# A change to a kernel

A Trainium2 kernel in Tile. Each change is traced through the code before it is run; then its result is given, and at the end why.

## The inputs

From the reference program:

~~~python
D_MODEL = 2048
BATCH = 1
SEQ = 256
DEPTH = 1
MEM_LEN = 256
HEAD_DIM = 128
MOBA_HEADS = 8
MOBA_BLOCK = 256
MOBA_TOPK = 3
MOBA_Q_CHUNK = 16
DIL_CONFIGS = ((128, 1), (512, 4), (2048, 16))
DIL_HEADS_PER_GROUP = 4
MEM_HEADS = 4
MEM_HEAD_DIM = 256
ROPE_THETA = 10000.0
RMS_EPS = 1e-6
NEG = -1e30
N_BRANCH = 3
W_A = MOBA_HEADS * HEAD_DIM
W_B_QKV = len(DIL_CONFIGS) * DIL_HEADS_PER_GROUP * HEAD_DIM
W_B_OUT = DIL_HEADS_PER_GROUP * HEAD_DIM
W_M = MEM_HEADS * MEM_HEAD_DIM
IN_SPLITS = (W_A, W_A, W_A, W_A, W_B_QKV, W_B_QKV, W_B_QKV, W_B_OUT, W_M, W_M, N_BRANCH * D_MODEL)
IN_WIDTH = sum(IN_SPLITS)
D_MIX = D_MODEL
D_LRU = D_MIX // 2
D_RET = D_MIX - D_LRU
LRU_BLOCKS = 8
LRU_BLOCK_W = D_LRU // LRU_BLOCKS
CONV_W = 4
LRU_C = 8.0
RET_HEADS = 8
RET_HD = D_RET // RET_HEADS
CHUNK = 128
ROPE_BASE = 10000.0
D_FF = ((8 * D_MODEL + 3 * 256 - 1) // (3 * 256)) * 256
EPS = 1e-6
D_IN = 2 * D_LRU + 4 * D_RET
_drawn_inputs = setup_inputs
def setup_inputs(seed=0):
    out = dict(first_inputs(seed))
    for name, value in second_inputs(seed + 1).items():
        if name != "x":
            out[name + "_2"] = value
    return out
def setup_inputs(seed=0):
    import zlib
    import numpy as np
    out = dict(_drawn_inputs(seed))
    spreads = {}
    factors = {'norm_in_g': 4.155,
     'norm_mem_g': 8.0,
     'ln1_w_2': 2.993,
     'conv_b_2': 9.186,
     'gate_a_b_2': 64.0,
     'gate_x_b_2': 64.0,
     'ret_gn_w_2': 6.805,
     'ln2_w_2': 3.998,
     'final_norm_w_2': 7.622}
    for name, (base, spread) in spreads.items():
        noise = np.random.default_rng([zlib.crc32(name.encode()), seed]).standard_normal(out[name].shape)
        drawn = base * np.exp(spread * noise) if base else spread * noise
        out[name] = __import__('jax').numpy.asarray(drawn.astype(out[name].dtype))
    for name, factor in factors.items():
        out[name] = (out[name] * factor).astype(out[name].dtype)
    return out
~~~

## The kernel

This version passes the check below. Parts that the changes do not touch are left out, as marked.

~~~python
from collections import deque
from contextlib import ExitStack
import numpy as np
import concourse.bass as bass
import concourse.tile as tile
from concourse import mybir
from concourse._compat import with_exitstack
F32 = mybir.dt.float32
F32R = mybir.dt.float32r
AF = mybir.ActivationFunctionType
ALU = mybir.AluOpType
AX = mybir.AxisListType
P = 128
S = 256
D = 2048
NT = 2
KD = D // P
NCH = 4
EPS = 1e-6
DFF = 5632
NSLOT = 27
STEPS = {
    "lx": "DDSSDDDD",
    "mg": "DDSSDDDD",
    "lu": "DDSDDDDD",
    "y2": "DDSSDDDD",
    "u2": "DDSSSDDD",
    "ff": "DDSSDDDD",
    "ff3": "DDSSDD",
}
PC = {}
_o = 0
for _n, _w in (("gmem", 16), ("gin", 16), ("gfin", 16), ("ln1", 16), ("ln2", 16), ("convw", 32),
               ("convb", 8), ("ba", 8), ("bx", 8), ("lam", 8), ("gn", 8)):
    PC[_n] = (_o, _w)
    _o += _w
NPAR = _o
CC = {}
_o = 0
for _n, _w in (("ident", 128), ("mask", 768), ("cos", 128), ("sin", 128)):
    CC[_n] = (_o, _w)
    _o += _w
NCONST = _o
@with_exitstack
def two_blocks(ctx: ExitStack, tc: tile.TileContext, x, xT, mem, memT, w_in, w_mem_kv, w_proj_a,
               w_proj_b, w_proj_m, w_out, w_in2, gaw, gxw, w_out2, w_gate, w_up, w_down,
               params, gfin_row, wfin_row, consts, decay, out):
    nc = tc.nc
    cp = ctx.enter_context(tc.tile_pool(name="cp", bufs=1))
    wp = ctx.enter_context(tc.tile_pool(name="wp", bufs=4))
    sp = ctx.enter_context(tc.tile_pool(name="sp", bufs=NSLOT))
    tp = ctx.enter_context(tc.tile_pool(name="tp", bufs=2))
    pp = ctx.enter_context(tc.tile_pool(name="pp", bufs=8, space=bass.MemoryType.PSUM))
    V = nc.vector
    A = nc.scalar
    def slot(shape, name, dt=F32):
        return sp.tile(shape, dt, tag="s4", name=name)
    def w512(name, shape=(P, 512)):
        return tp.tile(list(shape), F32, tag="w512", name=name, bufs=8)
    def small(shape, name, bufs=2):
        return tp.tile(shape, F32, tag=name, name=name, bufs=bufs)
    def f32(ap):
        return ap.bitcast(F32)
    def bank(name, shape=(P, 512)):
        return pp.tile(list(shape), F32, tag="ps", name=name)
    urgent = deque()
    queue = deque()
    done = set()
    def later(key, *pieces, q=queue):
        for i, p in enumerate(pieces):
            q.append((key if i == len(pieces) - 1 else None, p))
    def soon(key, *pieces):
        later(key, *pieces, q=urgent)
    def pause():
        pass
    def issue():
        key, piece = (urgent or queue).popleft()
        piece()
        if key is not None:
            done.add(key)
    def need(key):
        while key not in done:
            issue()
    par = cp.tile([P, NPAR], F32, name="par")
    nc.sync.dma_start(par, params)
    cst = cp.tile([P, NCONST], F32, name="cst")
# ... lines 87 to 91 left out
    mhalf = cp.tile([P, 8], F32, name="mhalf")
    V.memset(mhalf, -0.5)
    def pc(name, i=0, n=1):
        o = PC[name][0] + i
        return par[:, o:o + n]
    class Lhs:
        def __init__(self, kinds=""):
            self.kinds = kinds
            self.chunks = []
            self.sums = {}
        def add(self, name):
            hi = slot([P, 4, S], name + "h", F32R)
            lo = slot([P, 4, S], name + "l", F32R)
            c = len(self.chunks)
            for i in (2 * c, 2 * c + 1):
                if self.kinds[i:i + 1] == "S":
                    self.sums[i] = slot([P, 2, 4, P], f"{name}x", F32R)
            key = f"{name}#{len(done)}#{len(queue)}#{len(urgent)}#{len(self.chunks)}"
            self.chunks.append((hi, lo, key))
            return self.chunks[-1]
        def __call__(self, kt):
            hi, lo, key = self.chunks[kt // 4]
            need(key)
            return hi[:, kt % 4], lo[:, kt % 4]
        def put(self, i, src, gains=None, gain=None):
            hi, lo, _ = self.chunks[i // 2]
            d = slice(2 * (i % 2), 2 * (i % 2) + 2)
            if i not in self.sums:
                if gains is None:
                    split(flat(hi[:, d]), flat(lo[:, d]), src, gain)
                else:
                    for k in range(2):
                        split(hi[:, d][:, k], lo[:, d][:, k], src[:, k * S:(k + 1) * S], gains[:, k:k + 1])
                return
            a = tp.tile([P, 8, P], F32, tag="pt", name="fa")
            if gains is None:
                A.activation(flat(a[:, 0:4]), src, AF.Copy, scale=1.0 if gain is None else gain)
            else:
                for k in range(2):
                    A.activation(flat(a[:, 2 * k:2 * k + 2]), src[:, k * S:(k + 1) * S], AF.Copy, scale=gains[:, k:k + 1])
            for o, i0, i1 in ((4, 1, 3), (5, 0, 4), (6, 2, 5), (7, 1, 0)):
                V.tensor_tensor(out=a[:, o], in0=a[:, i0], in1=a[:, i1], op=ALU.subtract)
            split(flat(hi[:, d]), flat(lo[:, d]), flat(a[:, 0:4]))
            split(flat(self.sums[i][:, 0]), flat(self.sums[i][:, 1]), flat(a[:, 4:8]))
    def gemm(name, w, r0, nk, col0, lhs, fine=False, tail=False, rate=1):
        ps = [bank(name) for _ in range(NT)]
        n_tail = 8 if tail else 0
        held = []
        def products(kt, t, hi, lo):
            xh, xl = lhs(kt)
            c = slice(t * P, (t + 1) * P)
            nc.tensor.matmul(ps[t], xh[:, c], hi, start=(kt == 0), stop=False)
            nc.tensor.matmul(ps[t], xh[:, c], lo, start=False, stop=False)
            nc.tensor.matmul(ps[t], xl[:, c], hi, start=False, stop=(kt == nk - 1))
        for g in range(0, nk, 4):
            n4 = min(4, nk - g)
            raw = wp.tile([P, 4, 512], F32, tag="raw", name="raw", bufs=3)
            cuts = (0, 1, 2, 4) if fine and g == 0 else (0, n4)
            if fine and g:
                lhs(g)
            for a, b in zip(cuts, cuts[1:]):
                if fine and g == 0:
                    lhs.fetch(0, a, b)
                nc.sync.dma_start(
                    raw[:, a:b],
                    w[r0 + (g + a) * P:r0 + (g + b) * P, col0:col0 + 512].rearrange("(k p) n -> p k n", p=P))
            for h in range(0, n4, 2):
                hi = wp.tile([P, 2, 512], F32R, tag="hi", name="hi")
                lo = wp.tile([P, 2, 512], F32R, tag="lo", name="lo")
                cuts = (0, 1, 2) if fine and g + h == 0 else (0, 2)
                for a, b in zip(cuts, cuts[1:]):
                    A.activation(hi[:, a:b], raw[:, h + a:h + b], AF.Copy)
                    V.tensor_tensor(out=lo[:, a:b], in0=raw[:, h + a:h + b], in1=f32(hi[:, a:b]), op=ALU.subtract)
                for k in range(2):
                    kt = g + h + k
                    if kt >= nk - n_tail:
                        held.append((kt, hi[:, k], lo[:, k]))
                        continue
                    for t in range(NT):
                        products(kt, t, hi[:, k], lo[:, k])
                for _ in range(rate):
                    if urgent or queue:
                        issue()
        for t in range(NT):
            for kt, hi, lo in held:
                products(kt, t, hi, lo)
        return ps
    def pair_gemm(name, wa, ca, wb, cb, lhs, r0=0):
        kinds = lhs.kinds
        n = len(kinds)
        s0, s1 = kinds.index("S"), kinds.rindex("S")
        assert 0 < s0 and s1 < n - 1 and set(kinds[s0:s1 + 1]) == {"S"}
        n_d, n_s = 2 * (n - (s1 + 1 - s0)), s1 + 1 - s0
        starts = {b: (0, n_s) for b in "167"} | {b: (0, n_d + n_s) for b in "234"}
        starts["5"] = 0, 2 * s0, 2 * s0 + n_s, n_d + n_s
        ps, count = {}, {}
        def product(b, xh, xl, hi, lo):
            if b not in ps:
                ps[b] = bank(name + b)
                count[b] = 0
            first = count[b] in starts[b]
            count[b] += 1
            ends = count[b] in starts[b]
            nc.tensor.matmul(ps[b], xh, hi, start=first, stop=False)
            nc.tensor.matmul(ps[b], xh, lo, start=False, stop=False)
            nc.tensor.matmul(ps[b], xl, hi, start=False, stop=ends)
        def parts(src, m=2):
            hi = wp.tile([P, 2, 512], F32R, tag="hi", name="hi")
            lo = wp.tile([P, 2, 512], F32R, tag="lo", name="lo")
            split(hi[:, 0:m], lo[:, 0:m], src)
            return hi, lo
        def side():
            if urgent or queue:
                issue()
        p1, e, v, y = [None] * 4
        for i, kind in enumerate(kinds):
            raw = wp.tile([P, 4, 512], F32, tag="raw", name="raw", bufs=3)
            for j, (wt, c) in enumerate(((wa, ca), (wb, cb))):
                nc.sync.dma_start(raw[:, 2 * j:2 * j + 2], wt[r0 + i * 256:r0 + (i + 1) * 256,
                                                              c:c + 512].rearrange("(k p) n -> p k n", p=P))
            lhs(2 * i)
            xh, xl, _ = lhs.chunks[i // 2]
            k0 = 2 * (i % 2)
            def x(t, k):
                c = slice(t * P, (t + 1) * P)
                return xh[:, k0 + k, c], xl[:, k0 + k, c]
            if kind == "S":
                sums = lhs.sums[i]
                form = {"1": x(0, 0), "2": x(0, 1), "4": x(1, 1)}
                for m, b in enumerate("5637"):
                    form[b] = sums[:, 0, m], sums[:, 1, m]
                t13 = tp.tile([P, 2, 512], F32, tag="prob", name="t13")
                t24 = tp.tile([P, 2, 512], F32, tag="pt", name="t24")
                V.tensor_tensor(out=t13, in0=raw[:, 2:3].to_broadcast([P, 2, 512]), in1=raw[:, 0::3], op=ALU.add)
                V.tensor_tensor(out=t24[:, 0], in0=t13[:, 0], in1=raw[:, 3], op=ALU.add)
                V.tensor_tensor(out=t24[:, 1], in0=t24[:, 0], in1=raw[:, 1], op=ALU.add)
                for src, banks in ((raw[:, 0:2], "12"), (t13, "57"), (t24, "64"), (raw[:, 3:4], "3")):
                    hi, lo = parts(src, len(banks))
                    for m, b in enumerate(banks):
                        product(b, *form[b], hi[:, m], lo[:, m])
                    if banks in ("57", "3"):
                        side()
            else:
                for j, banks in enumerate(("24", "35")):
                    hi, lo = parts(raw[:, 2 * j:2 * j + 2])
                    order = [(b, k) for k in range(2) for b in banks]
                    if i in (s0 - 1, s1 + 1, n - 1):
                        order.sort(key=lambda o: banks.index(o[0]))
                    for b, k in order:
                        product(b, *x(banks.index(b), k), hi[:, k], lo[:, k])
                    side()
            if i == s0 - 1:
                e = w512("ee")
                A.activation(e, ps["5"], AF.Copy)
            if i == s1:
                p1, v, y, z = w512("p1"), w512("vv"), w512("yy"), w512("zz")
                A.activation(p1, ps["1"], AF.Copy)
                V.tensor_tensor(out=v, in0=ps["6"], in1=p1, op=ALU.subtract)
                V.tensor_tensor(out=y, in0=ps["5"], in1=v, op=ALU.add)
                V.tensor_tensor(out=v, in0=ps["7"], in1=v, op=ALU.add)
                V.tensor_tensor(out=z, in0=ps["7"], in1=y, op=ALU.add)
                V.tensor_tensor(out=e, in0=e, in1=z, op=ALU.add)
        V.tensor_tensor(out=p1, in0=ps["2"], in1=p1, op=ALU.add)
        V.tensor_tensor(out=v, in0=ps["4"], in1=v, op=ALU.subtract)
        V.tensor_tensor(out=y, in0=ps["3"], in1=y, op=ALU.add)
        V.tensor_tensor(out=e, in0=ps["5"], in1=e, op=ALU.add)
        return (p1, v), (y, e)
    def square_sum(src, acc):
        junk = w512("junk")
        A.activation(junk, src, AF.Square, accum_out=acc)
    def rstd_from(ss, name, r=None):
        n = ss.shape[1]
        v = small([P, n], name + "v", 1)
        V.reduce_sum(v, ss, axis=AX.X)
        V.tensor_scalar(out=v, in0=v, scalar1=1.0 / D, scalar2=EPS, op0=ALU.mult, op1=ALU.add)
        if r is None:
            r = cp.tile([P, n], F32, name=name)
        nc.gpsimd.tensor_tensor(out=r, in0=v, in1=mhalf[:, 0:n], op=ALU.pow)
        return r
    def half_of(r, name):
        h = cp.tile([P, NT], F32, name=name)
        V.tensor_scalar(out=h, in0=r, scalar1=0.5, scalar2=None, op0=ALU.mult)
        return h
    def split(hi, lo, src, gain=None):
        if gain is None:
            A.activation(hi, src, AF.Copy)
            V.tensor_tensor(out=lo, in0=src, in1=f32(hi), op=ALU.subtract)
        else:
            A.activation(hi, src, AF.Copy, scale=gain)
            V.scalar_tensor_tensor(out=lo, in0=src, scalar=gain, in1=f32(hi), op0=ALU.mult, op1=ALU.subtract)
    def flat(ap):
        return ap.rearrange("p k s -> p (k s)")
    def transposed(name, blocks):
        ps = bank(name)
        for i, b in enumerate(blocks):
            nc.tensor.transpose(ps[:, i * P:(i + 1) * P], b, ident)
        return ps
    def next_lhs(lhs, name, src, gains=None, gain=None):
        hi, lo, key = lhs.add(name)
        i = 2 * (len(lhs.chunks) - 1)
        def piece(k2):
            ty = transposed("trm", [src[:, t, (2 * k2 + k) * P:(2 * k2 + k + 1) * P]
                                    for k in range(2) for t in range(NT)])
            lhs.put(i + k2, ty, None if gains is None else gains[:, 2 * k2:2 * k2 + 2], gain)
        soon(key, lambda: piece(0), lambda: piece(1))
    def load_T(src, gname, nm, apart=False, kinds=""):
        lhs = Lhs(kinds)
        raws = {}
        def fetch(c, a=0, b=4):
            if c not in raws:
                raws[c] = slot([P, 4, S], nm + "raw")
            nc.sync.dma_start(raws[c][:, a:b],
                              src[c * 512 + a * P:c * 512 + b * P].rearrange("(k p) s -> p k s", p=P))
        lhs.fetch = fetch
        for c in range(NCH):
            hi, lo, key = lhs.add(f"{nm}{c}")
            def piece(c=c, hi=hi, lo=lo):
                if c or not apart:
                    fetch(c)
                for h in range(2):
                    lhs.put(2 * c + h, flat(raws[c][:, 2 * h:2 * h + 2]), pc(gname, 4 * c + 2 * h, 2))
            later(key, piece)
        return lhs
    def token_stats(src, nm, key, r, hr):
        ss = small([P, NT, NCH], nm + "ss", 1)
        def piece(c):
            t_ = slot([P, NT, 512], nm + "tok")
            nc.sync.dma_start(t_, src.rearrange("(t p) d -> p t d", p=P)[:, :, c * 512:(c + 1) * 512])
            for t in range(NT):
                square_sum(t_[:, t], ss[:, t, c:c + 1])
        def last():
            rstd_from(ss, nm + "r", r)
            if hr is not None:
                V.tensor_scalar(out=hr, in0=r, scalar1=0.5, scalar2=None, op0=ALU.mult)
        later(key, *[lambda c=c: piece(c) for c in range(NCH)], last)
    def evac_T(ps, r, dst):
        for t in range(NT):
            tmp = w512("ev")
            A.activation(tmp, ps[t], AF.Copy, scale=r[:, t:t + 1])
            def piece(t=t, tmp=tmp):
                tr = transposed("trq", [tmp[:, i * P:(i + 1) * P] for i in range(4)])
                A.activation(dst[:, :, t * P:(t + 1) * P], tr.rearrange("p (k c) -> p k c", k=4), AF.Copy)
            soon(None, piece)
    def evac_v(ps, r, name):
        dst = slot([P, NT, 512], name)
        for t in range(NT):
            A.activation(dst[:, t], ps[t], AF.Copy, scale=r[:, t:t + 1])
        return dst
    def evac_silu(ps, hr, name):
        dst = slot([P, NT, 512], name)
        for t in range(NT):
            th = w512("th")
            A.activation(th, ps[t], AF.Tanh, scale=hr[:, t:t + 1])
            V.scalar_tensor_tensor(out=dst[:, t], in0=th, scalar=1.0, in1=ps[t], op0=ALU.add, op1=ALU.mult)
        return dst
    def rope_tables(r, nm):
        cs = cp.tile([P, NT, 64], F32, name=nm + "c", tag="ropec")
        sn = cp.tile([P, NT, 2, 64], F32, name=nm + "s", tag="ropes")
        for t in range(NT):
            V.tensor_scalar(out=cs[:, t], in0=cosT[:, t], scalar1=r[:, t:t + 1], scalar2=None, op0=ALU.mult)
            V.tensor_scalar(out=sn[:, t, 1], in0=sinT[:, t], scalar1=r[:, t:t + 1], scalar2=None, op0=ALU.mult)
            V.tensor_scalar(out=sn[:, t, 0], in0=sn[:, t, 1], scalar1=-1.0, scalar2=None, op0=ALU.mult)
        return cs, sn
    def evac_rope(ps, tables, name):
        cs, sn = tables
        dst = slot([P, 4, S], name)
        for t in range(NT):
            src = ps[t].rearrange("p (h e d) -> p h e d", h=4, e=2)
            a = w512("ra", (P, 4, 2, 64))
            b = w512("rb", (P, 4, 2, 64))
            ct = cs[:, t].unsqueeze(1).unsqueeze(1).to_broadcast([P, 4, 2, 64])
            st = [sn[:, t, i].unsqueeze(1).to_broadcast([P, 4, 64]) for i in range(2)]
            V.tensor_tensor(out=a, in0=src, in1=ct, op=ALU.mult)
            V.tensor_tensor(out=b[:, :, 0], in0=src[:, :, 1], in1=st[0], op=ALU.mult)
            V.tensor_tensor(out=b[:, :, 1], in0=src[:, :, 0], in1=st[1], op=ALU.mult)
            V.tensor_tensor(out=a, in0=a, in1=b, op=ALU.add)
            def piece(t=t, a=a):
                tr = transposed("trq", [a[:, i].rearrange("p e d -> p (e d)") for i in range(4)])
                A.activation(dst[:, :, t * P:(t + 1) * P], tr.rearrange("p (k c) -> p k c", k=4), AF.Copy)
            soon(None, piece)
        return dst
    def prob_tile(name):
        return tp.tile([P, 768], F32, tag="prob", name=name)
    def pt_tile(name):
        return tp.tile([P, 768], F32, tag="pt", name=name)
    def inverse(l, hr, shape, name):
        rl = small(shape, name)
        V.reciprocal(rl, l)
        if len(shape) == 2:
            V.tensor_tensor(out=rl, in0=rl, in1=hr, op=ALU.mult)
        else:
            V.tensor_tensor(out=rl, in0=rl, in1=hr.unsqueeze(1).to_broadcast(shape), op=ALU.mult)
        return rl
    r_mem = cp.tile([P, NT], F32, name="r_mem")
    r_x = cp.tile([P, NT], F32, name="r_x")
    hr_x = cp.tile([P, NT], F32, name="hr_x")
# ... lines 388 to 397 left out
    lx = load_T(xT, "gin", "hn", kinds=STEPS["lx"])
# ... lines 399 to 401 left out
    for c, ps in enumerate(pair_gemm("qm", w_in, 9216, w_in, 9728, lx)):
# ... lines 403 to 405 left out
    for ps in pair_gemm("zm", w_in, 10240, w_in, 10752, lx):
        zm.append(evac_silu(ps, hr_x, "zm"))
    tabs = rope_tables(r_x, "rx")
    def mem_attention(lhs, c):
        scale = 256.0 ** -0.5
        hi, lo, key = lhs.add(f"ym{c}")
        st = {}
        def scores(i):
# ... lines 414 to 423 left out
            if i == 0:
                st["pr"] = tp.tile([P, 2, NT, S], F32, tag="prob", name="probm")
# ... lines 426 to 429 left out
        def turn(i):
            pr = st["pr"]
            tr = transposed("trp", [pr[:, i, t, m * P:(m + 1) * P] for m in range(2) for t in range(NT)])
            pt = pt_tile("ptm")
            A.activation(pt[:, 0:512], tr, AF.Copy)
            st["pt"] = pt
# ... lines 436 to 447 left out
        def finish(i):
            y = st["y"]
            ty = transposed("trm", [y[:, t, k * P:(k + 1) * P] for k in range(2) for t in range(NT)])
            d = slice(2 * i, 2 * i + 2)
            split(flat(hi[:, d]), flat(lo[:, d]), ty)
# ... lines 453 to 467 left out
    def causal_attention(hi, lo, c, hp, key):
        scale = 128.0 ** -0.5
        st = {}
        def scores(i):
# ... lines 472 to 483 left out
            if i == 0:
                st["l"] = small([P, 2, NT], "l")
                st["pr"] = prob_tile("proba")
                st["pt"] = pt_tile("pta")
            for t, (b, e) in enumerate(((0, P), (P, 3 * P))):
                A.activation(st["pr"][:, i * 384 + b:i * 384 + e], sc[:, b:e], AF.Exp, scale=scale,
                             bias=nb[:, t:t + 1], accum_out=st["l"][:, i, t:t + 1])
            if i:
                st["rl"] = inverse(st["l"], hr_x, [P, 2, NT], "rl")
        def turn(i):
            pr, pt = st["pr"], st["pt"]
            tr = transposed("trp", [pr[:, i * 384 + b * P:i * 384 + (b + 1) * P] for b in range(3)])
            A.activation(pt[:, i * 384:(i + 1) * 384], tr[:, 0:384], AF.Copy)
        def values():
            pt, rl = st["pt"], st["rl"]
            o = bank("oa", (P, 2, NT, P))
            for i in range(2):
                hc = slice((2 * hp + i) * P, (2 * hp + i + 1) * P)
                pb = pt[:, i * 384:(i + 1) * 384]
                nc.tensor.matmul(o[:, i, 0], pb[:, 0:P], va[c][:, 0, hc], start=True, stop=True)
                nc.tensor.matmul(o[:, i, 1], pb[:, P:2 * P], va[c][:, 0, hc], start=True, stop=False)
                nc.tensor.matmul(o[:, i, 1], pb[:, 2 * P:3 * P], va[c][:, 1, hc], start=False, stop=True)
            y = w512("ya", (P, 2, NT, P))
            for i in range(2):
                h = 2 * hp + i
# ... lines 509 to 512 left out
        def finish():
            y = st["y"]
            ty = transposed("trm", [y[:, i, t] for i in range(2) for t in range(NT)])
            d = slice(2 * hp, 2 * hp + 2)
            split(flat(hi[:, d]), flat(lo[:, d]), ty)
        later(key, lambda: scores(0), lambda: scores(1), lambda: turn(0), lambda: turn(1), values, finish)
    ya = Lhs()
    for c in range(2):
        hi, lo, key = ya.add(f"ya{c}")
        for hp in range(2):
            causal_attention(hi, lo, c, hp, key if hp else None)
    merged = [slot([P, NT, 512], f"mg{c}") for c in range(NCH)]
    def gate_pair(gcol, c):
        ths = []
        col = 11264 + gcol * D + c * 512
        for ps in pair_gemm("gate", w_in, col, w_in, col + 512, lx):
            th = slot([P, NT, 512], "thg")
            for t in range(NT):
                A.activation(th[:, t], ps[t], AF.Tanh, scale=hr_x[:, t:t + 1])
            ths.append(th)
        return ths
    def project(c, th, w_proj, nk, lhs, first=False):
        pp = gemm("proj", w_proj, 0, nk, c * 512, lhs)
        for t in range(NT):
            if first:
                V.scalar_tensor_tensor(out=merged[c][:, t], in0=th[:, t], scalar=1.0, in1=pp[t],
                                       op0=ALU.add, op1=ALU.mult)
            else:
                tmp = w512("br")
                V.scalar_tensor_tensor(out=tmp, in0=th[:, t], scalar=1.0, in1=pp[t],
                                       op0=ALU.add, op1=ALU.mult)
                V.tensor_tensor(out=merged[c][:, t], in0=merged[c][:, t], in1=tmp, op=ALU.add)
    for g, w_proj, nk, lhs in ((2, w_proj_m, 8, ym), (0, w_proj_a, 8, ya)):
        for c in (0, 2):
            for i, th in enumerate(gate_pair(g, c)):
                project(c + i, th, w_proj, nk, lhs, g == 2)
    qb, kb, vb = [], [], []
    def bcol(n, g):
        return 4096 + 1536 * n + g * 512
    def rope_b(ps, name):
        return evac_rope(ps, tabs, name)
    def v_b(ps, name):
        return evac_v(ps, r_x, name)
    def z_b(ps, name):
        return evac_silu(ps, hr_x, name)
    into = {0: (qb, rope_b, "qbT"), 1: (kb, rope_b, "kbT"), 2: (vb, v_b, "vb"), 3: ([], z_b, "zb")}
    for one, two in (((0, 0), (2, 0)), ((1, 0), (2, 1)), ((0, 1), (2, 2)), ((1, 1), (3, 0)), ((0, 2), (1, 2))):
        for (n, g), ps in zip((one, two), pair_gemm("b", w_in, bcol(*one), w_in, bcol(*two), lx)):
            to, evac, name = into[n]
            to.append(evac(ps, name))
    zb, = into[3][0]
    def dilated_attention(hi, lo, j, key):
        scale = 128.0 ** -0.5
        st = {}
        pts = [None, None]
        def scores(t):
            if t == 0:
                st["l"] = small([P, NT], "lb")
            b = 1 - t
            pr = prob_tile("probb")
            for k in range(t + 1):
                d = k + 1 - t
                sc = bank("scb")
                for g in range(3):
                    nc.tensor.matmul(sc[:, g * P:(g + 1) * P], qb[g][:, j, t * P:(t + 1) * P],
                                     kb[g][:, j, k * P:(k + 1) * P], start=True, stop=True)
                V.tensor_tensor(out=pr[:, d * 384:(d + 1) * 384], in0=sc[:, 0:384], in1=mask[:, d], op=ALU.add)
            mx = small([P, 1], "mxb")
            V.reduce_max(mx, pr[:, b * 384:768], axis=AX.X)
            nb = small([P, 1], "nbb")
            V.tensor_scalar(out=nb, in0=mx, scalar1=-scale, scalar2=None, op0=ALU.mult)
            A.activation(pr[:, b * 384:768], pr[:, b * 384:768], AF.Exp, scale=scale, bias=nb,
                         accum_out=st["l"][:, t:t + 1])
            st["pr"] = pr
            pts[t] = pt_tile("ptb")
        def turn(t, d):
            pr, pt = st["pr"], pts[t]
            tr = transposed("trp", [pr[:, d * 384 + g * P:d * 384 + (g + 1) * P] for g in range(3)])
            A.activation(pt[:, d * 384:(d + 1) * 384], tr[:, 0:384], AF.Copy)
        def values():
            rl = inverse(st["l"], hr_x, [P, NT], "rlb")
            o = bank("ob")
            for t in range(NT):
                mm = [(k + 1 - t, g, k) for k in range(t + 1) for g in range(3)]
                for n, (d, g, k) in enumerate(mm):
                    nc.tensor.matmul(o[:, t * P:(t + 1) * P], pts[t][:, d * 384 + g * P:d * 384 + (g + 1) * P],
                                     vb[g][:, k, j * P:(j + 1) * P], start=(n == 0), stop=(n == len(mm) - 1))
            y = w512("yb", (P, NT, 256))
            for t in range(NT):
                V.scalar_tensor_tensor(out=y[:, t, 0:P], in0=o[:, t * P:(t + 1) * P], scalar=rl[:, t:t + 1],
                                       in1=zb[:, t, j * P:(j + 1) * P], op0=ALU.mult, op1=ALU.mult)
            st["y"] = y
        def finish():
            y = st["y"]
            ty = transposed("trm", [y[:, t, 0:P] for t in range(NT)])
            split(hi[:, j], lo[:, j], ty[:, 0:S])
        later(key, lambda: scores(0), lambda: turn(0, 1), lambda: scores(1), lambda: turn(1, 0),
              lambda: turn(1, 1), values, finish)
    yb = Lhs()
    hi, lo, key = yb.add("yb")
    for j in range(4):
        dilated_attention(hi, lo, j, key if j == 3 else None)
    ths = gate_pair(1, 0) + gate_pair(1, 2)
    mg = Lhs(STEPS["mg"])
    for c in range(NCH):
        project(c, ths[c], w_proj_b, 4, yb)
        next_lhs(mg, f"mgT{c}", merged[c], gain=0.5)
    gg = cp.tile([P, 16], F32, name="gg")
    V.tensor_tensor(out=gg, in0=pc("gfin", 0, 16), in1=pc("ln1", 0, 16), op=ALU.mult)
    x1 = []
    lu = Lhs(STEPS["lu"])
    ss1 = small([P, NT, NCH], "ss1", 1)
    ss2 = small([P, NT, NCH], "ss2", 1)
    for c in range(NCH):
        xr = slot([P, NT, 512], "xres")
        nc.sync.dma_start(xr, x.rearrange("(t p) d -> p t d", p=P)[:, :, c * 512:(c + 1) * 512])
        gf = w512("gfb")
        nc.sync.dma_start(gf, gfin_row[:, c * 512:(c + 1) * 512].to_broadcast([P, 512]))
        if c % 2 == 0:
            both = pair_gemm("wo", w_out, c * 512, w_out, c * 512 + 512, mg)
        ps = both[c % 2]
        x1c = slot([P, NT, 512], f"x1{c}")
        for t in range(NT):
            V.tensor_tensor(out=x1c[:, t], in0=ps[t], in1=xr[:, t], op=ALU.add)
        next_lhs(lu, f"u{c}", x1c, gains=gg[:, 4 * c:4 * c + 4])
        def piece(c=c, x1c=x1c, gf=gf):
            for t in range(NT):
                square_sum(x1c[:, t], ss1[:, t, c:c + 1])
                V.tensor_tensor(out=x1c[:, t], in0=x1c[:, t], in1=gf, op=ALU.mult)
                square_sum(x1c[:, t], ss2[:, t, c:c + 1])
        later(f"x1s{c}", piece)
        x1.append(x1c)
    r1 = cp.tile([P, NT], F32, name="r1")
    rr = cp.tile([P, NT], F32, name="rr")
    hrr = cp.tile([P, NT], F32, name="hrr")
    def between():
        rstd_from(ss1, "r1", r1)
        v2 = small([P, NT], "v2", 1)
        V.reduce_sum(v2, ss2, axis=AX.X)
        V.tensor_tensor(out=v2, in0=v2, in1=r1, op=ALU.mult)
        V.tensor_tensor(out=v2, in0=v2, in1=r1, op=ALU.mult)
        V.tensor_scalar(out=v2, in0=v2, scalar1=1.0 / D, scalar2=EPS, op0=ALU.mult, op1=ALU.add)
        r2 = small([P, NT], "r2", 1)
        nc.gpsimd.tensor_tensor(out=r2, in0=v2, in1=mhalf[:, 0:NT], op=ALU.pow)
        V.tensor_tensor(out=rr, in0=r1, in1=r2, op=ALU.mult)
        V.tensor_scalar(out=hrr, in0=rr, scalar1=0.5, scalar2=None, op0=ALU.mult)
    later("rr", between)
    c8 = cp.tile([P, 8], F32, name="c8")
    nc8 = cp.tile([P, 8], F32, name="nc8")
    nba = cp.tile([P, 8], F32, name="nba")
    hbx = cp.tile([P, 8], F32, name="hbx")
    wa = slot([P, 8, P], "wa")
    wx = slot([P, 8, P], "wx")
    def lru_params():
        nc.sync.dma_start(wa, gaw.rearrange("n c d -> c n d"))
        nc.sync.dma_start(wx, gxw.rearrange("n c d -> c n d"))
        lam = pc("lam", 0, 8)
        e_ = cp.tile([P, 8], F32, name="lam_e")
        V.scalar_tensor_tensor(out=e_, in0=lam, scalar=-1.0, in1=lam, op0=ALU.mult, op1=ALU.max)
        A.activation(e_, e_, AF.Exp, scale=-1.0)
        den = cp.tile([P, 8], F32, name="lam_d")
        V.tensor_scalar(out=den, in0=e_, scalar1=2.0, scalar2=None, op0=ALU.add)
        V.reciprocal(den, den)
        z_ = cp.tile([P, 8], F32, name="lam_z")
        V.tensor_tensor(out=z_, in0=e_, in1=den, op=ALU.mult)
        z2 = cp.tile([P, 8], F32, name="lam_z2")
        V.tensor_tensor(out=z2, in0=z_, in1=z_, op=ALU.mult)
        pl = cp.tile([P, 8], F32, name="lam_p")
        V.tensor_scalar(out=pl, in0=z2, scalar1=1.0 / 17.0, scalar2=None, op0=ALU.mult)
        for k in range(7, 0, -1):
            V.scalar_tensor_tensor(out=pl, in0=pl, scalar=1.0 / (2 * k + 1), in1=z2, op0=ALU.add, op1=ALU.mult)
        V.scalar_tensor_tensor(out=pl, in0=pl, scalar=1.0, in1=z_, op0=ALU.add, op1=ALU.mult)
        mn = cp.tile([P, 8], F32, name="lam_m")
        V.tensor_scalar(out=mn, in0=lam, scalar1=0.0, scalar2=8.0, op0=ALU.min, op1=ALU.mult)
        V.scalar_tensor_tensor(out=c8, in0=pl, scalar=-16.0, in1=mn, op0=ALU.mult, op1=ALU.add)
        V.tensor_scalar(out=nc8, in0=c8, scalar1=-1.0, scalar2=None, op0=ALU.mult)
        V.tensor_scalar(out=nba, in0=pc("ba", 0, 8), scalar1=-1.0, scalar2=None, op0=ALU.mult)
        V.tensor_scalar(out=hbx, in0=pc("bx", 0, 8), scalar1=0.5, scalar2=None, op0=ALU.mult)
    def lru(ps, c):
        u = slot([P, 4, S], f"lu{c}")
        a = slot([P, 4, S], f"la{c}")
        q = slot([P, 4, S], f"lq{c}")
        tk = []
        for t in range(NT):
            tmp = w512("ev")
            A.activation(tmp, ps[t], AF.Copy, scale=rr[:, t:t + 1])
            tk.append(tmp)
        def conv(k2):
            tr = transposed("trc", [tk[t][:, (2 * k2 + k) * P:(2 * k2 + k + 1) * P]
                                    for k in range(2) for t in range(NT)])
            for k in range(2):
                n = 2 * k2 + k
                b = 4 * c + n
                xs = tr[:, k * S:(k + 1) * S]
                V.tensor_scalar(out=u[:, n], in0=xs, scalar1=pc("convw", 24 + b), scalar2=pc("convb", b),
                                op0=ALU.mult, op1=ALU.add)
                for s in range(1, 4):
                    V.scalar_tensor_tensor(out=u[:, n, s:S], in0=xs[:, 0:S - s], scalar=pc("convw", (3 - s) * 8 + b),
                                           in1=u[:, n, s:S], op0=ALU.mult, op1=ALU.add)
        def gates(n):
            b = 4 * c + n
            pg = bank("pg", (P, 2, S))
            nc.tensor.matmul(pg[:, 0], wa[:, b], u[:, n], start=True, stop=True)
            nc.tensor.matmul(pg[:, 1], wx[:, b], u[:, n], start=True, stop=True)
            r_ = tp.tile([P, S], F32, tag="lr", name="lr", bufs=1)
            A.activation(r_, pg[:, 0], AF.Exp, scale=-1.0, bias=nba[:, b:b + 1])
            i_ = w512("li", (P, S))
            A.activation(i_, pg[:, 1], AF.Tanh, scale=0.5, bias=hbx[:, b:b + 1])
            V.tensor_scalar(out=r_, in0=r_, scalar1=1.0, scalar2=None, op0=ALU.add)
            V.reciprocal(r_, r_)
            V.scalar_tensor_tensor(out=u[:, n], in0=i_, scalar=1.0, in1=u[:, n], op0=ALU.add, op1=ALU.mult)
            def decays():
                A.activation(a[:, n], r_, AF.Exp, scale=c8[:, b:b + 1])
                A.activation(r_, r_, AF.Tanh, scale=nc8[:, b:b + 1])
                V.tensor_tensor(out=q[:, n], in0=a[:, n], in1=a[:, n], op=ALU.mult)
                V.scalar_tensor_tensor(out=q[:, n], in0=q[:, n], scalar=1.0, in1=r_, op0=ALU.add, op1=ALU.mult)
            queue.extendleft(((None, pause), (None, decays), (None, pause)))
        def root():
            A.activation(q, q, AF.Sqrt)
        def scan(n):
            V.tensor_tensor(out=q[:, n], in0=q[:, n], in1=u[:, n], op=ALU.mult)
            V.tensor_tensor_scan(out=u[:, n], data0=a[:, n], data1=q[:, n], initial=0.0, op0=ALU.mult, op1=ALU.add)
        later(f"lru{c}", lambda: conv(0), pause, lambda: conv(1), pause, *[lambda n=n: gates(n) for n in range(4)], root,
              *[lambda n=n: scan(n) for n in range(4)])
        return u
    later("lrup", lru_params)
    hl = []
    for c, ps in enumerate(pair_gemm("lx", w_in2, 0, w_in2, 512, lu)):
        need("rr")
        hl.append(lru(ps, c))
    dec = slot([P, 4, S], "dec0"), slot([P, 4, S], "dec1")
    for i in range(2):
        nc.sync.dma_start(dec[i], decay[:, 4 * i:4 * i + 4])
    tabs2 = rope_tables(rr, "rr")
    on = []
    def retention(c):
        onc = slot([P, NT, 512], f"on{c}")
        for hp in range(2):
            st = {}
            def scores(hp=hp, st=st):
                sT = prob_tile("sret")
                for i in range(2):
                    sc = bank("scr")
                    h = 2 * hp + i
                    nc.tensor.matmul(sc[:, 0:S], rk[c][:, h, 0:P], rq[c][:, h, :], start=True, stop=True)
                    nc.tensor.matmul(sc[:, S:S + P], rk[c][:, h, P:S], rq[c][:, h, P:S], start=True, stop=True)
                    V.tensor_tensor(out=sT[:, i * 384:i * 384 + S], in0=sc[:, 0:S], in1=dec[c][:, h], op=ALU.mult)
                    V.tensor_tensor(out=sT[:, i * 384 + S:(i + 1) * 384], in0=sc[:, S:S + P],
                                    in1=dec[c][:, h, 0:P], op=ALU.mult)
                st["s"] = sT
            def values(hp=hp, st=st):
                sT = st["s"]
                o = bank("or", (P, 2, NT, P))
                for i in range(2):
                    hc = slice((2 * hp + i) * P, (2 * hp + i + 1) * P)
                    s_ = sT[:, i * 384:(i + 1) * 384]
                    nc.tensor.matmul(o[:, i, 0], s_[:, 0:P], rv[c][:, 0, hc], start=True, stop=True)
                    nc.tensor.matmul(o[:, i, 1], s_[:, P:S], rv[c][:, 0, hc], start=True, stop=False)
                    nc.tensor.matmul(o[:, i, 1], s_[:, S:S + P], rv[c][:, 1, hc], start=False, stop=True)
                bs = small([P, 4, 6], "bn")
                mvv = small([P, 4, 2], "mvv")
                for i in range(2):
                    for t in range(NT):
                        V.bn_stats(bs[:, 2 * i + t], o[:, i, t])
                        V.bn_aggr(mvv[:, 2 * i + t], bs[:, 2 * i + t])
                rs = small([P, 4], "rs")
                V.tensor_scalar(out=rs, in0=mvv[:, :, 1], scalar1=EPS, scalar2=None, op0=ALU.add)
                nc.gpsimd.tensor_tensor(out=rs, in0=rs, in1=mhalf[:, 0:4], op=ALU.pow)
                V.tensor_tensor(out=rs.rearrange("p (i t) -> p i t", i=2), in0=rs.rearrange("p (i t) -> p i t", i=2),
                                in1=hrr.unsqueeze(1).to_broadcast([P, 2, NT]), op=ALU.mult)
                for i in range(2):
                    h = 2 * hp + i
                    for t in range(NT):
                        V.tensor_scalar(out=onc[:, t, h * P:(h + 1) * P], in0=o[:, i, t],
                                        scalar1=mvv[:, 2 * i + t, 0:1], scalar2=rs[:, 2 * i + t:2 * i + t + 1],
                                        op0=ALU.subtract, op1=ALU.mult)
            later(f"on{c}" if hp else None, scores, pause, values)
        return onc
    rq, rk, rv = [], [], []
    for c in range(2):
        q, v = pair_gemm("rqv", w_in2, 2048 + c * 512, w_in2, 4096 + c * 512, lu)
        rq.append(evac_rope(q, tabs2, "rqT"))
        rv.append(evac_v(v, rr, "rv"))
        if c == 0:
            rks = pair_gemm("rk", w_in2, 3072, w_in2, 3584, lu)
            for ps in rks:
                rk.append(evac_rope(ps, tabs2, "rkT"))
        on.append(retention(c))
    y2 = Lhs(STEPS["y2"])
    GC = 0.7978845608028654
    def gelu_branch(c, ps):
        gl = slot([P, NT, 512], "gl")
        for t in range(NT):
            g = gl[:, t]
            A.activation(g, ps[t], AF.Copy, scale=rr[:, t:t + 1])
            g2 = w512("g2")
            A.activation(g2, ps[t], AF.Square, scale=rr[:, t:t + 1])
            V.tensor_scalar(out=g2, in0=g2, scalar1=0.044715, scalar2=1.0, op0=ALU.mult, op1=ALU.add)
            V.tensor_tensor(out=g2, in0=g2, in1=g, op=ALU.mult)
            A.activation(g2, g2, AF.Tanh, scale=GC)
            V.scalar_tensor_tensor(out=g, in0=g2, scalar=1.0, in1=g, op0=ALU.add, op1=ALU.mult)
        hi, lo, key = y2.add(f"yl{c}")
        def piece(k2):
            need(f"lru{c}")
            ty = transposed("trm", [gl[:, t, (2 * k2 + k) * P:(2 * k2 + k + 1) * P]
                                    for k in range(2) for t in range(NT)])
            d = slice(2 * k2, 2 * k2 + 2)
            y = w512("yl")
            V.scalar_tensor_tensor(out=y, in0=flat(hl[c][:, d]), scalar=0.25, in1=ty, op0=ALU.mult, op1=ALU.mult)
            y2.put(2 * c + k2, y)
        later(key, pause, pause, lambda: piece(0), lambda: piece(1))
    for c, ps in enumerate(pair_gemm("lg", w_in2, 1024, w_in2, 1536, lu)):
        gelu_branch(c, ps)
    for c, ps in enumerate(pair_gemm("rg", w_in2, 5120, w_in2, 5632, lu)):
        sz = evac_silu(ps, hrr, "rsz")
        need(f"on{c}")
        for t in range(NT):
            V.tensor_tensor(out=sz[:, t], in0=sz[:, t], in1=on[c][:, t], op=ALU.mult)
        soon(None, pause)
        next_lhs(y2, f"yr{c}", sz, gains=pc("gn", 4 * c, 4))
    h1 = x1
    lu2 = Lhs(STEPS["u2"])
    ss3 = small([P, NT, NCH], "ss3", 1)
    for c in range(NCH):
        if c % 2 == 0:
            both = pair_gemm("wo2", w_out2, c * 512, w_out2, c * 512 + 512, y2)
        ps = both[c % 2]
        for t in range(NT):
            V.scalar_tensor_tensor(out=h1[c][:, t], in0=h1[c][:, t], scalar=r1[:, t:t + 1], in1=ps[t],
                                   op0=ALU.mult, op1=ALU.add)
        next_lhs(lu2, f"u2{c}", h1[c], gains=pc("ln2", 4 * c, 4))
        def piece(c=c):
            for t in range(NT):
                square_sum(h1[c][:, t], ss3[:, t, c:c + 1])
        later(f"h1s{c}", piece)
    r3 = cp.tile([P, NT], F32, name="r3")
    hr3 = cp.tile([P, NT], F32, name="hr3")
    hr33 = cp.tile([P, NT], F32, name="hr33")
    def r3_piece():
        rstd_from(ss3, "r3", r3)
        V.tensor_scalar(out=hr3, in0=r3, scalar1=0.5, scalar2=None, op0=ALU.mult)
        V.tensor_tensor(out=hr33, in0=hr3, in1=r3, op=ALU.mult)
    later("r3", r3_piece)
    parts = ((0, 4), (4, 4), (8, 3))
    ss4 = [small([P, 1, NCH], f"ss4{t}", 1) for t in range(NT)]
    ot = out.rearrange("(t p) d -> p t d", p=P)
    def finish_tile(t, r4):
        for c in range(NCH):
            if c % 2:
                V.tensor_scalar(out=h1[c][:, t], in0=h1[c][:, t], scalar1=r4, scalar2=None, op0=ALU.mult)
            else:
                A.activation(h1[c][:, t], h1[c][:, t], AF.Copy, scale=r4)
            (nc.sync if c % 2 else nc.scalar).dma_start(ot[:, t, c * 512:(c + 1) * 512], h1[c][:, t])
    for f0, nf in parts:
        ff = Lhs(STEPS["ff" if nf == 4 else "ff3"])
        for f in range(f0, f0 + nf):
            pg, pu = pair_gemm("gu", w_gate, f * 512, w_up, f * 512, lu2)
            need("r3")
            sg = slot([P, NT, 512], "sg")
            for t in range(NT):
                th = w512("th")
                A.activation(th, pg[t], AF.Tanh, scale=hr3[:, t:t + 1])
                V.scalar_tensor_tensor(out=sg[:, t], in0=th, scalar=1.0, in1=pg[t], op0=ALU.add, op1=ALU.mult)
                V.scalar_tensor_tensor(out=sg[:, t], in0=pu[t], scalar=hr33[:, t:t + 1], in1=sg[:, t],
                                       op0=ALU.mult, op1=ALU.mult)
            soon(None, pause)
            next_lhs(ff, f"ff{f}", sg)
        final = f0 + nf == 11
        for c in range(NCH):
            if final:
                fw = w512("fwb")
                nc.sync.dma_start(fw, wfin_row[:, c * 512:(c + 1) * 512].to_broadcast([P, 512]))
            if final and c >= 2:
                ps = gemm("fd", w_down, f0 * 512, 4 * nf, c * 512, ff, tail=(c == NCH - 1))
            else:
                if c % 2 == 0:
                    both = pair_gemm("fd", w_down, c * 512, w_down, c * 512 + 512, ff, r0=f0 * 512)
                ps = both[c % 2]
            for t in range(NT):
# ... lines 892 to 920 left out
    lg = np.log1p(-np.exp2(-5.0 - h))
# ... lines 922 to 924 left out
_OUTS = [((1, 256, 2048), 'float32')]
def kernel(**inputs):
# ... lines 927 to 929 left out
    def cols(v):
        return v.reshape(-1, P).T
# ... lines 932 to 947 left out
    for name, v in ins.items():
        v = np.ascontiguousarray(v)
        arrays[f"in_{name}_dram"] = v
        args.append(nc.dram_tensor(f"in_{name}_dram", v.shape, mybir.dt.from_np(v.dtype), kind="ExternalInput").ap())
    o = nc.dram_tensor("out_0_dram", (S, D), F32, kind="ExternalOutput").ap()
# ... lines 953 to 957 left out
~~~

## The check

Each version is built for the chip and then run in the instruction-level simulator with its race detector on. The run must end, and the outputs must be finite and agree with the reference within bounds. A version can fail by a data race, a semaphore race, a deadlock, NaN or inf, wrong values, a read of memory that it has not written, or a refusal by the build. The simulator fills memory that was never written with NaN and refuses most reads of bytes that still belong to an earlier tile. Tile gives a tile its slot at its first write; tiles of one tag take their slots in the order in which the code first writes them, while other ready work may be reordered; a deadlock over slots is found when the kernel is built.

## Change 1, to the kernel above

~~~diff
--- before.py
+++ after.py
@@ -21,12 +21,9 @@
 NSLOT = 27
 STEPS = {
     "lx": "DDSSDDDD",
-    "mg": "DDSSDDDD",
-    "lu": "DDSDDDDD",
-    "y2": "DDSSDDDD",
-    "u2": "DDSSSDDD",
-    "ff": "DDSSDDDD",
-    "ff3": "DDSSDD",
+    "u2": "DDSDSDSD",
+    "ff": "DDSDSDDD",
+    "ff3": "DDSDSD",
 }
 PC = {}
 _o = 0
@@ -180,21 +177,18 @@
         kinds = lhs.kinds
         n = len(kinds)
         s0, s1 = kinds.index("S"), kinds.rindex("S")
-        assert 0 < s0 and s1 < n - 1 and set(kinds[s0:s1 + 1]) == {"S"}
-        n_d, n_s = 2 * (n - (s1 + 1 - s0)), s1 + 1 - s0
-        starts = {b: (0, n_s) for b in "167"} | {b: (0, n_d + n_s) for b in "234"}
-        starts["5"] = 0, 2 * s0, 2 * s0 + n_s, n_d + n_s
-        ps, count = {}, {}
+        n_s = kinds.count("S")
+        n_d = 2 * (n - n_s)
+        left = {b: n_s for b in "1567"} | {b: n_d + n_s for b in "234"} | {"8": n_d}
+        ps = {}
         def product(b, xh, xl, hi, lo):
-            if b not in ps:
+            first = b not in ps
+            if first:
                 ps[b] = bank(name + b)
-                count[b] = 0
-            first = count[b] in starts[b]
-            count[b] += 1
-            ends = count[b] in starts[b]
+            left[b] -= 1
             nc.tensor.matmul(ps[b], xh, hi, start=first, stop=False)
             nc.tensor.matmul(ps[b], xh, lo, start=False, stop=False)
-            nc.tensor.matmul(ps[b], xl, hi, start=False, stop=ends)
+            nc.tensor.matmul(ps[b], xl, hi, start=False, stop=(left[b] == 0))
         def parts(src, m=2):
             hi = wp.tile([P, 2, 512], F32R, tag="hi", name="hi")
             lo = wp.tile([P, 2, 512], F32R, tag="lo", name="lo")
@@ -203,7 +197,7 @@
         def side():
             if urgent or queue:
                 issue()
-        p1, e, v, y = [None] * 4
+        p1, v, w, y = [None] * 4
         for i, kind in enumerate(kinds):
             raw = wp.tile([P, 4, 512], F32, tag="raw", name="raw", bufs=3)
             for j, (wt, c) in enumerate(((wa, ca), (wb, cb))):
@@ -229,33 +223,28 @@
                     hi, lo = parts(src, len(banks))
                     for m, b in enumerate(banks):
                         product(b, *form[b], hi[:, m], lo[:, m])
-                    if banks in ("57", "3"):
-                        side()
             else:
-                for j, banks in enumerate(("24", "35")):
+                for j, banks in enumerate(("24", "38")):
                     hi, lo = parts(raw[:, 2 * j:2 * j + 2])
                     order = [(b, k) for k in range(2) for b in banks]
-                    if i in (s0 - 1, s1 + 1, n - 1):
+                    if i == n - 1:
                         order.sort(key=lambda o: banks.index(o[0]))
                     for b, k in order:
                         product(b, *x(banks.index(b), k), hi[:, k], lo[:, k])
-                    side()
-            if i == s0 - 1:
-                e = w512("ee")
-                A.activation(e, ps["5"], AF.Copy)
+                    if not s0 < i < s1:
+                        side()
             if i == s1:
-                p1, v, y, z = w512("p1"), w512("vv"), w512("yy"), w512("zz")
+                p1, v, w, y = [w512(x) for x in ("p1", "vv", "ww", "yy")]
                 A.activation(p1, ps["1"], AF.Copy)
                 V.tensor_tensor(out=v, in0=ps["6"], in1=p1, op=ALU.subtract)
+                V.tensor_tensor(out=w, in0=ps["7"], in1=v, op=ALU.add)
                 V.tensor_tensor(out=y, in0=ps["5"], in1=v, op=ALU.add)
-                V.tensor_tensor(out=v, in0=ps["7"], in1=v, op=ALU.add)
-                V.tensor_tensor(out=z, in0=ps["7"], in1=y, op=ALU.add)
-                V.tensor_tensor(out=e, in0=e, in1=z, op=ALU.add)
+                V.tensor_tensor(out=v, in0=ps["5"], in1=w, op=ALU.add)
         V.tensor_tensor(out=p1, in0=ps["2"], in1=p1, op=ALU.add)
-        V.tensor_tensor(out=v, in0=ps["4"], in1=v, op=ALU.subtract)
+        V.tensor_tensor(out=w, in0=ps["4"], in1=w, op=ALU.subtract)
         V.tensor_tensor(out=y, in0=ps["3"], in1=y, op=ALU.add)
-        V.tensor_tensor(out=e, in0=ps["5"], in1=e, op=ALU.add)
-        return (p1, v), (y, e)
+        V.tensor_tensor(out=v, in0=ps["8"], in1=v, op=ALU.add)
+        return (p1, w), (y, v)
     def square_sum(src, acc):
         junk = w512("junk")
         A.activation(junk, src, AF.Square, accum_out=acc)
@@ -531,6 +520,12 @@
                 A.activation(th[:, t], ps[t], AF.Tanh, scale=hr_x[:, t:t + 1])
             ths.append(th)
         return ths
+    def gate_one(gcol, c):
+        ps = gemm("gate", w_in, 0, KD, 11264 + gcol * D + c * 512, lx)
+        th = slot([P, NT, 512], "thg")
+        for t in range(NT):
+            A.activation(th[:, t], ps[t], AF.Tanh, scale=hr_x[:, t:t + 1])
+        return th
     def project(c, th, w_proj, nk, lhs, first=False):
         pp = gemm("proj", w_proj, 0, nk, c * 512, lhs)
         for t in range(NT):
@@ -612,15 +607,15 @@
     hi, lo, key = yb.add("yb")
     for j in range(4):
         dilated_attention(hi, lo, j, key if j == 3 else None)
-    ths = gate_pair(1, 0) + gate_pair(1, 2)
-    mg = Lhs(STEPS["mg"])
+    ths = [gate_one(1, c) for c in range(NCH)]
+    mg = Lhs()
     for c in range(NCH):
         project(c, ths[c], w_proj_b, 4, yb)
         next_lhs(mg, f"mgT{c}", merged[c], gain=0.5)
     gg = cp.tile([P, 16], F32, name="gg")
     V.tensor_tensor(out=gg, in0=pc("gfin", 0, 16), in1=pc("ln1", 0, 16), op=ALU.mult)
     x1 = []
-    lu = Lhs(STEPS["lu"])
+    lu = Lhs()
     ss1 = small([P, NT, NCH], "ss1", 1)
     ss2 = small([P, NT, NCH], "ss2", 1)
     for c in range(NCH):
@@ -628,9 +623,7 @@
         nc.sync.dma_start(xr, x.rearrange("(t p) d -> p t d", p=P)[:, :, c * 512:(c + 1) * 512])
         gf = w512("gfb")
         nc.sync.dma_start(gf, gfin_row[:, c * 512:(c + 1) * 512].to_broadcast([P, 512]))
-        if c % 2 == 0:
-            both = pair_gemm("wo", w_out, c * 512, w_out, c * 512 + 512, mg)
-        ps = both[c % 2]
+        ps = gemm("wo", w_out, 0, KD, c * 512, mg)
         x1c = slot([P, NT, 512], f"x1{c}")
         for t in range(NT):
             V.tensor_tensor(out=x1c[:, t], in0=ps[t], in1=xr[:, t], op=ALU.add)
@@ -737,7 +730,8 @@
         return u
     later("lrup", lru_params)
     hl = []
-    for c, ps in enumerate(pair_gemm("lx", w_in2, 0, w_in2, 512, lu)):
+    for c in range(2):
+        ps = gemm("lx", w_in2, 0, KD, c * 512, lu)
         need("rr")
         hl.append(lru(ps, c))
     dec = slot([P, 4, S], "dec0"), slot([P, 4, S], "dec1")
@@ -790,15 +784,11 @@
         return onc
     rq, rk, rv = [], [], []
     for c in range(2):
-        q, v = pair_gemm("rqv", w_in2, 2048 + c * 512, w_in2, 4096 + c * 512, lu)
-        rq.append(evac_rope(q, tabs2, "rqT"))
-        rv.append(evac_v(v, rr, "rv"))
-        if c == 0:
-            rks = pair_gemm("rk", w_in2, 3072, w_in2, 3584, lu)
-            for ps in rks:
-                rk.append(evac_rope(ps, tabs2, "rkT"))
+        rq.append(evac_rope(gemm("rq", w_in2, 0, KD, 2048 + c * 512, lu), tabs2, "rqT"))
+        rk.append(evac_rope(gemm("rk", w_in2, 0, KD, 3072 + c * 512, lu), tabs2, "rkT"))
+        rv.append(evac_v(gemm("rv", w_in2, 0, KD, 4096 + c * 512, lu), rr, "rv"))
         on.append(retention(c))
-    y2 = Lhs(STEPS["y2"])
+    y2 = Lhs()
     GC = 0.7978845608028654
     def gelu_branch(c, ps):
         gl = slot([P, NT, 512], "gl")
@@ -821,10 +811,10 @@
             V.scalar_tensor_tensor(out=y, in0=flat(hl[c][:, d]), scalar=0.25, in1=ty, op0=ALU.mult, op1=ALU.mult)
             y2.put(2 * c + k2, y)
         later(key, pause, pause, lambda: piece(0), lambda: piece(1))
-    for c, ps in enumerate(pair_gemm("lg", w_in2, 1024, w_in2, 1536, lu)):
-        gelu_branch(c, ps)
-    for c, ps in enumerate(pair_gemm("rg", w_in2, 5120, w_in2, 5632, lu)):
-        sz = evac_silu(ps, hrr, "rsz")
+    for c in range(2):
+        gelu_branch(c, gemm("lg", w_in2, 0, KD, 1024 + c * 512, lu))
+    for c in range(2):
+        sz = evac_silu(gemm("rg", w_in2, 0, KD, 5120 + c * 512, lu), hrr, "rsz")
         need(f"on{c}")
         for t in range(NT):
             V.tensor_tensor(out=sz[:, t], in0=sz[:, t], in1=on[c][:, t], op=ALU.mult)
@@ -834,9 +824,7 @@
     lu2 = Lhs(STEPS["u2"])
     ss3 = small([P, NT, NCH], "ss3", 1)
     for c in range(NCH):
-        if c % 2 == 0:
-            both = pair_gemm("wo2", w_out2, c * 512, w_out2, c * 512 + 512, y2)
-        ps = both[c % 2]
+        ps = gemm("wo2", w_out2, 0, KD, c * 512, y2)
         for t in range(NT):
             V.scalar_tensor_tensor(out=h1[c][:, t], in0=h1[c][:, t], scalar=r1[:, t:t + 1], in1=ps[t],
                                    op0=ALU.mult, op1=ALU.add)
~~~

### Trace

**1. Hunks in order.**
- STEPS: drops mg, lu and y2; u2 becomes "DDSDSDSD", ff "DDSDSDDD", ff3 "DDSDSD" (slot tag `s4`).
- `pair_gemm`: counters `left`, new bank "8" (tag `ps`, 8 bufs), `side()` only on D steps outside (s0, s1), four `w512` tiles instead of five, new recombination.
- `gate_one`: one `gemm`, two banks, one slot; replaces `gate_pair(1, ·)`.
- mg, lu, y2 become `Lhs()`; wo, lx, rq, rk, rv, lg, rg and wo2 become `gemm`.

**2. Group counts.** For lx, n=8, n_s=2, n_d=12. Bank 2 receives two products per D step (k=0,1) and one per S step, 14 in all; `left["2"]` = 14. Bank 8 receives 12 = n_d. Banks 1, 5, 6, 7 get 2. For u2, n_s=3 and n_d=10: bank 4 gets 13, bank 7 gets 3. ff3: n=6, n_s=2, n_d=8. Every group therefore starts once, on its first product, and stops on its last. The Trainium skill's PSUM page says a second `first_mm` in a bank clears its bits; here `start=first` is true once per tile, and each group has its own bank. Banks 1, 5, 6 and 7 end at i == s1, exactly where they are read.

**3. Algebra.** Blocks: raw0=B11, raw1=B21, raw2=B12, raw3=B22. Left sums: a4=A21-A22, a5=A11-A21+A22, a6=A12-a5, a7=A21-A11. P5=a4(B11+B12), P7=a7(B12+B22), P6=a5(B11+B12+B22), P4=A22(all four), P3=a6·B22.
- w = P7+P6-P1, so P4-w: A11 cancels, A21 keeps B11, A22 keeps B21. That is C21.
- y = P3+P5+P6-P1: A11·B12 + A12·B22, A21 and A22 cancel. C12.
- v = P5+w: A11 cancels, A21·B12 + A22·B22. C22.

D steps put x(1,k)·wb in bank 8, matching `ps["8"]`, and `"38".index` gives t=0 and t=1. The return `(p1, w), (y, v)` is (C11,C21),(C12,C22). The comprehension variable `x` stays in its own scope and leaves `def x` alone. Each vector op has at most one PSUM input.

**4. All eight banks held.** From i=s0 to i=s1, banks 2, 4, 3, 8, 1, 5, 6, 7 are occupied. Can any piece that calls `transposed` be issued in that window? `side()` cannot, but `lhs(2 * i)` calls `need(key)`.
- lx: s0=2, s1=3, both in chunk 1. `need` at i=2 comes before the S banks are written. At i=4 the reads of 1, 5, 6, 7 are already traced.
- u2: i=4 needs chunk 2 and i=6 needs chunk 3. After wo2 c=3, urgent holds two pieces of chunk 3; chunks 0 to 2 went during the next wo2 gemms (8 issues each, urgent first). In the first "gu", the two `side()` calls of i=0 issue both. Done before i=2.
- ff: urgent holds pause, piece0, piece1 for f=3; i=0 issues two and i=1 the third. The last S is at i=4, chunk 2, finished during gu f=3 (4 sides at i=0,1).
- ff3: chunk 2 (f=10) has three urgent items, all gone by i=1; i=4 needs it.

No `need` issues anything inside the full window.

**5. Tags `prob` and `pt` (2 bufs) across S steps.** t13 and t24 take one of each. Causal attention holds one `st["pr"]` and one `st["pt"]`, leaving one each, so S steps advance. Dilated attention holds `pts[0]` and `pts[1]`, both `pt`, until `values`. A t24 there would wait for `values`, which needs a bank, with none left. Does an S step meet it? The dilated pieces are queued after the last "b" pair and the gates that follow are now `gemm`, which has no t24. It must be checked that they end in time. The last b pair is two ropes, 4 urgent pieces; dilated is 4·7 = 28. Four gates issue 4·8 = 32. All are out before `project`, and no later `pair_gemm` comes before "gu".

**6. Slots during the gates.** Live: lx 8, merged 4, q/k/v 9, zb 1 = 22. th0 is 23. Gate 1 issues finish of j=0, yb hi and lo: 25. th1 is the 26th and th2 the 27th. th3 would be the 28th, but it is written from gate 3's finished banks, and gate 3 is the last reader of lx, so the slots of lx's chunks 0 to 2 are free by then. Does the rest of dilated still run? Its pieces need banks one or two at a time, each evacuated into `prob`, `pt` or `w512` or into already placed yb; six banks remain. j=3 is issued within gate 3 (8 issues: one of j=2, seven of j=3), ahead of proj's banks. Its reads free qb, kb, vb and zb. The version before had 28 wanted there (12 dilated pieces by the first pair, then yb 2 and two th), with other work passing the blocked write. The margin is exact but closes.

**7. Slots elsewhere.** Second block: lu 8, x1 4, wa/wx 2, u0/a0/q0 3, dec 2, rq0, rk0 = 21; lru0's 25 pieces end within the rv0 gemm (8+8+6, then 6), freeing a0 and q0. Then rv0, u1, a1, q1, rq1, rk1, rv1 reach 26, and lru1 ends in lg's first gemm. FF: h1 4, lu2 8+3, ff 8+2, sg 1 = 26, unchanged since u2 still has three S steps and ff two.

The first attention phases get 12 issues per pair instead of 16. With 10 causal pieces in the first gate pair: 22 + ya0 2 + th 2 = 26, then c=0 finishes within the first project. mem_attention is partly left out; its printed `st["pt"]` is one tile at a time.

**8. w512.** Pair tiles 4, held rope `a` at most 4, and these are transposed by the four sides of i=0,1 before s1 allocates. gf of c is read by x1s{c} in the next gemm (u pieces 2, then x1s), so at most two live.

**9. The new gemms' operands.** `gate_one` reads lx hi/lo: `put` on an S step still splits `a[:, 0:4]`, a plain copy of src, into hi/lo, so `gemm` sees unmodified x. Columns: 11264+2048+512c, 2048/3072/4096+512c, 1024+512c, 5120+512c, all as before. `rk[c]` and `rv[c]` are appended before `retention(c)`. y2 without kinds takes the plain `split` path, and no `pair_gemm` remains on mg, lu or y2, so `kinds.index("S")` never meets an empty string. x1's in-place gf multiply stays in the ordinary queue behind the urgent transposes that read x1.

**10. Weighing.** No wrong value or unwritten read follows from the lines. The riskiest new accesses are the bank-8 window, closed by `if not s0 < i < s1` with the two sides at i=0, and the gate banks, with 32 issues for 32 pieces. The remaining doubt is a slot or bank cycle found at build. The forecast is a pass.

Verdict before the run: it passes the check (chance of passing: 82 in 100).

### Result

The version passed the check. It also gave the right result on a Trainium2 chip.

## Why change 1 passed

A near version deadlocked:

~~~text
DeadlockException: Deadlock detected!
Tile raw_1918 (needed by I-1919, InstDMACopy from kernel.py::204) is waiting for a slot of tag 'raw' (without tag= or offset=, a tile's tag is its name) of pool 'wp' (bufs=3); all of that tag's slots are held by raw_1733, raw_1802, raw_1868.
Tile trp_1726 (needed by I-1727, InstMatmult from kernel.py::277) is waiting for a slot of tag 'ps' of pool 'pp' (bufs=8); all of that tag's slots are held by qva1_1682, qva2_1557, qva3_1591, qva4_1561, qva5_1693, qva6_1712, qva7_1697, qva8_1595.
If the tiles on a line above must be live at the same time, raise bufs= for their tag or give some of them another tag.
[cut]
~~~

From that version to this one:

~~~diff
--- before.py
+++ after.py
@@ -22,7 +22,7 @@
 STEPS = {
     "lx": "DDSSDDDD",
-    "u2": "DDSSSDDD",
-    "ff": "DDSSDDDD",
-    "ff3": "DDSSDD",
+    "u2": "DDSDSDSD",
+    "ff": "DDSDSDDD",
+    "ff3": "DDSDSD",
 }
 PC = {}
@@ -177,5 +177,5 @@
         kinds = lhs.kinds
         n = len(kinds)
-        s1 = kinds.rindex("S")
+        s0, s1 = kinds.index("S"), kinds.rindex("S")
         n_s = kinds.count("S")
         n_d = 2 * (n - n_s)
@@ -224,6 +224,4 @@
                     for m, b in enumerate(banks):
                         product(b, *form[b], hi[:, m], lo[:, m])
-                    if banks in ("57", "3"):
-                        side()
             else:
                 for j, banks in enumerate(("24", "38")):
@@ -234,5 +232,6 @@
                     for b, k in order:
                         product(b, *x(banks.index(b), k), hi[:, k], lo[:, k])
-                    side()
+                    if not s0 < i < s1:
+                        side()
             if i == s1:
                 p1, v, w, y = [w512(x) for x in ("p1", "vv", "ww", "yy")]
~~~

The easiest place to break is the stretch of `pair_gemm` from the first S step to `i == s1`. Banks "2", "4", "3", "8", "1", "5", "7" and "6" then fill all eight `ps` slots, and 1, 5, 6 and 7 are read only under `if i == s1`.

Once "6" is held too, a queued piece that calls `transposed` there needs a ninth bank. The near version called `side()` after "57" and "3". Its message shows `qva1` to `qva8` holding every slot while `trp_1726` waits. `trp_1726` is numbered after `qva6_1712` and before `raw_1733`, which fits the call after "3" in the first S step.

The waiting transpose feeds a `pt` tile, and the next S step's `t24` comes later in that tag. Likely `t24` waited behind it, so that step, and with it the release of the banks, never came. The three held `raw` tiles fit the steps behind. The message is cut and does not print the `pt` link.

This version removes the S-step calls. `if not s0 < i < s1` also silences D steps lying between S steps. Such D steps occur in "u2", "ff" and "ff3"; "lx" has no such step. The deciding rule, one slot per live bank and first writes in code order within a tag, comes from the check's text and the message.

The trace in hindsight. Step 4 decided it: it found all eight banks held and checked that neither `side()` nor `need` issues a transpose inside the window.

Step 10 is false in part: "the bank-8 window, closed by `if not s0 < i < s1`". With "lx", s0=2 and s1=3, so no i meets that test. There the window is closed by the removed calls after "57" and "3".

Step 9 is loose where it calls `a[:, 0:4]` "a plain copy of src". For "lx", `load_T` passes `pc(gname, ...)` as `gains`, so `put` writes src scaled by the gains. The D steps scale in the same way, so the step's conclusion stands.

The other counts hold on recount: 14 and 12 products, the algebra, 28 dilated pieces in 32 issues, 28 slots wanted against 27, 25 `lru` pieces.

The pass settles the open door on slot and bank cycles at build. Step 7's figures for the first attention phases, and its words on `mem_attention`, rested partly on left-out lines.

To carry over. When a change makes a block hold every PSUM slot, check each deferred-work call inside that stretch, and each `need`, for a piece that takes a bank. Follow also the shared tags through which a waiting piece could block the step that frees the banks.
